# A change to a kernel

A Trainium2 kernel in Tile. Each change is traced through the code before it is run; then its result is given, and at the end why.

## The inputs

From the reference program:

~~~python
D_MODEL = 2048
BATCH = 1
SEQ = 256
DEPTH = 1
N_HEADS = 16
QK_NOPE_DIM = 128
ROPE_DIM = 64
V_HEAD_DIM = 128
Q_LORA_RANK = 512
KV_LORA_RANK = 512
MLA_WIDTH = N_HEADS * V_HEAD_DIM
CONV_WIDTH = D_MODEL
CONV_K = 3
ROPE_THETA = 10000.0
RMS_EPS = 1e-6
BLOCK_Q = 128
IN_SPLIT = [
    Q_LORA_RANK,
    KV_LORA_RANK,
    ROPE_DIM,
    MLA_WIDTH,
    CONV_WIDTH,
    CONV_WIDTH,
    CONV_WIDTH,
    CONV_WIDTH,
    D_MODEL,
    D_MODEL,
]
IN_TOTAL = sum(IN_SPLIT)
CHUNK = 64
N_META = 16
Q_BLOCK = 128
N_BRANCH = 2
BRANCH_WIDTH = D_MODEL // 2
HD_A = 128
H_A = BRANCH_WIDTH // HD_A
KV_A = H_A // 2
ROT_A = HD_A // 4
H_IDX = D_MODEL // 128
D_IDX = 64
ROT_IDX = D_IDX // 4
TOPK_MAX = 256
DK_B = 128
H_B = BRANCH_WIDTH // DK_B
DV_B = BRANCH_WIDTH // H_B
ROPE_THETA_2 = 500000.0
EPS = 1e-6
N_IN = sum(SPLIT_SIZES)
_drawn_inputs = setup_inputs
def setup_inputs(seed=0):
    out = dict(first_inputs(seed))
    for name, value in second_inputs(seed + 1).items():
        if name != "x":
            out[name + "_2"] = value
    return out
def setup_inputs(seed=0):
    import zlib
    import numpy as np
    out = dict(_drawn_inputs(seed))
    spreads = {}
    factors = {'q_a_norm_g': 8.0,
     'kv_a_norm_g': 8.0,
     'post_norm_g': 3.682,
     'hgrn_lb_logits_2': 8.0,
     'norm_g_2': 5.945,
     'q_norm_g_2': 8.0,
     'k_norm_g_2': 8.0,
     'idx_k_norm_g_2': 8.0,
     'hgrn_out_norm_g_2': 8.0}
    for name, (base, spread) in spreads.items():
        noise = np.random.default_rng([zlib.crc32(name.encode()), seed]).standard_normal(out[name].shape)
        drawn = base * np.exp(spread * noise) if base else spread * noise
        out[name] = __import__('jax').numpy.asarray(drawn.astype(out[name].dtype))
    for name, factor in factors.items():
        out[name] = (out[name] * factor).astype(out[name].dtype)
    return out
~~~

## The kernel

This version passes the check below. Parts that the changes do not touch are left out, as marked.

~~~python
from contextlib import ExitStack
import numpy as np
import concourse.bass as bass
import concourse.tile as tile
from concourse import mybir
import concourse._compat as _compat
def _warn_once_fixed(msg, *args, **kwargs):
    kwargs.pop("level", None)
    pass
_compat.warn_once_per_call_stack = _warn_once_fixed
_compat.log.warn_once_per_call_stack = _warn_once_fixed
try:
# ... lines 13 to 21 left out
OP = mybir.AluOpType
PSUM = bass.MemoryType.PSUM
EPS = 1e-6
T = 256
NM = 16
TK = T + NM
# ... lines 28 to 35 left out
    A = np.arange
# ... lines 37 to 122 left out
PLAN = _plan()
NCH = len(PLAN)
# ... lines 125 to 131 left out
_CST = {}
# ... lines 133 to 136 left out
NCST = _n
def _constants():
# ... lines 139 to 142 left out
    c[:, _CST["mask"]] = np.concatenate([causal, np.zeros((128, 128)), causal], axis=1)
# ... lines 144 to 146 left out
    tabs = np.zeros((4, 128, TK), np.float32)
    pos = np.arange(TK).astype(np.float32)
    for i, (rd, size) in enumerate(((32, 128), (16, 64))):
        inv = (500000.0 ** (-np.arange(0, rd, 2) / rd)).astype(np.float32)
        ang = inv[:, None] * pos[None]
        cs = np.ones((size, TK), np.float32)
        sn = np.zeros((size, TK), np.float32)
        cs[:rd] = np.tile(np.cos(ang), (2, 1))
        sn[:rd] = np.concatenate([-np.sin(ang), np.sin(ang)])
# ... lines 156 to 160 left out
        B = 1 << j
        t = np.array([b * 2 * B + B + o for b in range(64 // B) for o in range(B)])
        m = (s[:, None] // (2 * B) == t[None] // (2 * B)) & (s[:, None] % (2 * B) < B)
        lev[:, j] = np.tile(m, (1, 2))
# ... lines 165 to 175 stand in the diff
        self.done = {}
        self.credit = 0.0
        self.now = 0
    def add(self, cost, fn, *args, after=()):
        self.q.append((cost, fn, args, after))
    def mark(self, key):
        self.done[key] = self.now
    def pop(self, late=True):
        for n, (cost, fn, args, after) in enumerate(self.q[:8]):
            if all(k[1:] in self.done if k[0] == "~" else k in self.done and (late or self.done[k] < self.now)
                   for k in after):
                self.q.pop(n)
                self.credit -= cost
                fn(*args)
                self.mark((fn.__name__,) + args[:2])
                return True
        return False
    def run(self, budget):
        self.credit = min(self.credit + budget, budget)
        while self.credit > 0 and self.q and self.pop(False):
            pass
    def need(self, key):
        while key not in self.done:
            assert self.q and self.pop(), key
def body(ctx, tc, a):
    nc = tc.nc
    PE, V, A, G = nc.tensor, nc.vector, nc.scalar, nc.gpsimd
    const = ctx.enter_context(tc.tile_pool(name="const", bufs=1))
    wpool = ctx.enter_context(tc.tile_pool(name="weights", bufs=1))
    dpool = ctx.enter_context(tc.tile_pool(name="dram", bufs=1, space=bass.MemoryType.DRAM))
# ... lines 206 to 218 stand in the diff
        return ppool.tile([128, 512], F32, name="sd", tag="sd", bufs=3)
    vec = const.tile([128, NVEC], F32, name="vec")
    A.dma_start(vec, a["vec"])
    cst = const.tile([128, NCST], F32, name="cst")
# ... lines 223 to 228 stand in the diff
    ones = cst[:, _CST["ones"]]
    raw, hi, lo = {}, {}, {}
    RAW = 4
    state = {"live": 0}
# ... lines 233 to 262 stand in the diff
        def put(self, src, sl=slice(None), scale=None):
            if scale is None:
                A.activation(self.h[:, sl], src, AF.Copy)
                V.tensor_sub(self.l[:, sl], src, self.h[:, sl].bitcast(F32))
            else:
                A.activation(self.h[:, sl], src, AF.Copy, scale=scale)
                V.scalar_tensor_tensor(self.l[:, sl], src, scale, self.h[:, sl].bitcast(F32),
                                       op0=OP.mult, op1=OP.subtract)
            return self
    def mm3(ps, i, ws, x, xs, first, last):
        wh, wl = hi[i][:, ws], lo[i][:, ws]
        PE.matmul(ps, wh, x.h[:, xs], start=first, stop=False)
        PE.matmul(ps, wh, x.l[:, xs], start=False, stop=False)
        PE.matmul(ps, wl, x.h[:, xs], start=False, stop=last)
    def mm_full(i, xs_list, sl=slice(0, T), half=None):
        ps = acc_bank()[:, :sl.stop - sl.start]
        nk = len(xs_list)
        for k in range(nk):
            if k == nk // 2 and half is not None:
                half()
            mm3(ps, i, slice(128 * k, 128 * k + 128), xs_list[k], sl, k == 0, k == nk - 1)
        return ps
    def mm_cols(i, xs_list, o, ncol):
        ps = acc_bank()[:, :T]
        nk = len(xs_list)
        for k in range(nk):
            mm3(ps, i, slice(ncol * k + 128 * o, ncol * k + 128 * o + 128), xs_list[k], slice(0, T),
                k == 0, k == nk - 1)
        return ps
    def rsqrt(out, v, y, u):
        A.activation(y, v, AF.Sqrt)
        V.reciprocal(y, y)
        V.tensor_mul(u, v, y)
# ... lines 296 to 301 stand in the diff
    rr = {}
    def x_dma(k):
        xin[k] = fine()
        nc.sync.dma_start(xin[k], a["xT"][:, 256 * k:256 * k + 256])
    def x_split(k):
        H1.append(Split().put(xin[k], scale=vc("pre_g", k)))
# ... lines 308 to 354 stand in the diff
        V.tensor_scalar(ang, ang, inv, None, op0=OP.mult)
        n = fine()
        big = 1.5 * 2.0 ** 23
        V.tensor_scalar(n, ang, 1.0 / (2 * np.pi), None, op0=OP.mult)
        V.tensor_scalar(n, n, big, None, op0=OP.add)
        V.tensor_scalar(n, n, big, None, op0=OP.subtract)
        c1 = 6.28125
        c2 = 0.0019350051879882812
        c3 = 2 * np.pi - c1 - c2
        for c in (c1, c2, c3):
# ... lines 365 to 370 stand in the diff
        ab = fine()
        A.activation(ab, ang, AF.Abs)
        V.tensor_scalar(ab, ab, -1.0, float(np.pi / 2), op0=OP.mult, op1=OP.add)
        A.activation(rr["cos"], ab, AF.Sin)
# ... lines 375 to 409 stand in the diff
        V.stream_shuffle(t[rows], ps, _swap(half))
        if g is None:
            V.tensor_mul(t[rows], t[rows], s)
            V.tensor_mul(out, ps, c)
        else:
            V.scalar_tensor_tensor(t[rows], t[rows], gs, s, op0=OP.mult, op1=OP.mult)
            V.scalar_tensor_tensor(out, ps, g, c, op0=OP.mult, op1=OP.mult)
        V.tensor_add(out, out, t[rows])
# ... lines 418 to 420 left out
    def krope_scale():
        V.tensor_mul(kr["k"], kr["k"], rr["r1"])
    KN, QN, QR, VV, PT, ATT = {}, {}, {}, {}, {}, {}
    SM = {}
    def attn_s1(h):
        ps = side_bank()[:, :384]
        e, half = h // 2, slice(64 * (h % 2), 64 * (h % 2) + 64)
        for t, sl, n in ((0, slice(0, 128), 128), (1, slice(128, 384), 256)):
            PE.matmul(ps[:, sl], QN[h][:, 128 * t:128 * t + 128], KN[h][:, :n], start=True, stop=False)
            PE.matmul(ps[:, sl], QR[e][half, 128 * t:128 * t + 128], kr["k"][half, :n], start=False, stop=True)
        p, m, sm = wide(384), col(2), col(2)
# ... lines 432 to 443 left out
        if h % 2:
            del QR[e]
    def attn_s2(h):
        ps = side_bank()[:, :384]
        for j in range(3):
            PE.transpose(ps[:, 128 * j:128 * j + 128], SM[h][:, 128 * j:128 * j + 128], ident)
        PT[h] = wide(384)
        A.activation(PT[h], ps, AF.Copy)
        del SM[h]
    def attn_s3(h):
        ps = side_bank()[:, :T]
        c = slice(128 * (h % 2), 128 * (h % 2) + 128)
# ... lines 456 to 459 left out
        A.activation(ATT[h], ps, AF.Copy)
        del PT[h]
        if h % 2:
            del VV[0, h // 2], VV[1, h // 2]
    for n in range(20):
        if 0 <= n - 3 < 16:
            side.add(0.3, attn_s3, n - 3, after=[("attn_s2", n - 3)])
# ... lines 467 to 484 stand in the diff
        V.scalar_tensor_tensor(U[f], u[:, 0:T], vc("cw0", f), U[f], op0=OP.mult, op1=OP.add)
    def silu(ps, r, n=T):
        z, s = fine(n), fine(n)
        V.tensor_mul(z, ps, r)
# ... lines 489 to 496 left out
    YC, YA, ACC, MG, OG, XT = [], [], {}, [], [], []
    def b_gate(f, ps):
        V.tensor_mul(U[f], ps, U[f])
        V.tensor_mul(U[f], U[f], rr["r1"])
    def z_conv(f, ps):
        z = silu(ps, rr["r1"])
        V.tensor_mul(z, z, U.pop(f))
        YC.append(Split().put(z))
    def g_conv(f, ps):
        tmp["g"] = gate(ps, rr["r1"])
    def o_conv(f, ps):
        ACC[f] = fine()
        V.tensor_mul(ACC[f], ps, tmp.pop("g"))
    def z_mla(h, ps):
        z = silu(ps, rr["r1"])
        V.tensor_mul(z, z, ATT.pop(h))
        YA.append(Split().put(z))
    def o_mla(f, ps):
        g = tmp.pop("g")
        V.tensor_mul(g, ps, g)
        V.tensor_add(g, g, ACC.pop(f))
        MG.append(Split().put(g))
    def out1(f, ps, s):
        sq = fine()
        A.activation(sq, ps, AF.Square)
        og = fine()
        if f < 15:
            A.activation(og, ps, AF.Copy, scale=vc("post_g", f))
        else:
            V.tensor_scalar(og, ps, vc("post_g", f), None, op0=OP.mult)
        OG.append(og)
        if f == 0:
            tmp["ss"] = sq
        elif f < 15:
# ... lines 531 to 539 stand in the diff
        return s
    def x_reload(f):
        t = fine()
        A.dma_start(t, a["xT"][:, 256 * f:256 * f + 256])
        XT.append(t)
    H2 = []
    XS = slice(NM, TK)
    meta = {}
    tabs = []
    def meta_load():
        meta["T"] = fine()
        A.dma_start(meta["T"], a["metaT"])
    def tab_load():
        for i in range(4):
            t = fine(TK)
# ... lines 555 to 571 stand in the diff
        H2.append(s)
    def h2_scaled(q):
        for k in range(4 * q, 4 * q + 4):
            G.tensor_tensor(XT[k], XT[k], rr["s"], op=OP.mult)
    def h2_put(ks, scale=False):
        def low(k):
            V.scalar_tensor_tensor(H2[k].l[:, XS], OG[k], vc("g2", k), H2[k].h[:, XS].bitcast(F32),
                                   op0=OP.mult, op1=OP.subtract)
        last = None
        for k in ks:
            if scale:
                V.tensor_mul(XT[k], XT[k], rr["s"])
            V.tensor_add(OG[k], XT[k], OG[k])
            A.activation(H2[k].h[:, XS], OG[k], AF.Copy, scale=vc("g2", k))
            if last is not None:
                low(last)
            last = k
# ... lines 589 to 616 stand in the diff
        V.reciprocal(t, t)
        rr["sinv"] = t
    def x1_make(k0):
        for k in range(k0, k0 + 4):
            G.tensor_tensor(OG[k], OG[k], rr["sinv"], op=OP.mult)
            nc.sync.dma_start(x1_dram[:, 256 * k:256 * k + 256], OG[k])
            OG[k] = None
    def x1_load(f):
        OG[f] = fine()
        A.dma_start(OG[f], x1_dram[:, 256 * f:256 * f + 256])
    ki, QI, WI = {}, {}, {}
    def kiw_evac(ps):
        ki["k"], ki["w"], ki["sq"] = fine(TK), fine(T), fine(TK)
        A.activation(ki["sq"][:64], ps[:64], AF.Square)
# ... lines 631 to 652 stand in the diff
        WI["w"] = w
    def qi_evac(t, ps):
        QI[t] = fine()
        rotate(ps, 8, tabs[2][:, NM:], tabs[3][:, NM:], QI[t])
    NK0 = NM + 128
    BOTH = ((0, slice(0, NK0), NK0), (1, slice(NK0, NK0 + TK), TK))
    sel = {}
    def idx_head(h):
        ps = side_bank()[:, :NK0 + TK]
        half = slice(64 * (h % 2), 64 * (h % 2) + 64)
        for t, sl, n in BOTH:
            PE.matmul(ps[:, sl], QI[h // 2][half, 128 * t:128 * t + 128], ki["k"][half, :n], start=True, stop=True)
        r = wide(NK0 + TK)
        A.activation(r, ps, AF.Relu)
        w = WI["w"]
        if h == 0:
            sel["s"] = wide(NK0 + TK)
        for t, sl, n in BOTH:
            wc = w[:, 16 * t + h:16 * t + h + 1]
            if h == 0:
                V.tensor_scalar(sel["s"][:, sl], r[:, sl], wc, None, op0=OP.mult)
            else:
                V.scalar_tensor_tensor(sel["s"][:, sl], r[:, sl], wc, sel["s"][:, sl], op0=OP.mult, op1=OP.add)
        if h % 2:
            del QI[h // 2]
# ... lines 678 to 681 left out
    def sel_round(r):
        s = sel["s"]
        for t, sl, n in BOTH:
            m8 = col(8)
            V.max(m8, s[:, sl])
            V.match_replace(s[:, sl], m8, s[:, sl], TAKEN)
    def sel_pen():
        s = sel["s"]
        V.tensor_scalar(s, s, -2e38, NEG, op0=OP.is_gt, op1=OP.mult)
    KA, Q2, V2, VM2, OA, fq = {}, {}, {}, {}, {}, {}
    def ka_evac(h, ps):
# ... lines 693 to 707 stand in the diff
        rotate(ps, 16, tabs[0][:, NM:], tabs[1][:, NM:], Q2[h], T, vc("qn_g"), vc("qn_gs"))
    def q2_stat(h):
        ps = side_bank()[:, :2]
        for t in range(2):
# ... lines 712 to 718 stand in the diff
        V.tensor_scalar(c, c, 1.0 / 128, EPS, op0=OP.mult, op1=OP.add)
        rsqrt(c, c, col(16), col(16))
        for t in range(2):
            V.tensor_scalar(c[:, t:16:2], c[:, t:16:2], rr["R2c"][:, t:t + 1], DSA_SCALE, op0=OP.mult, op1=OP.mult)
        fq["n"] = col(16)
        V.tensor_scalar(fq["n"], c, -1.0, None, op0=OP.mult)
    def va_evac(g, ps):
        V2[g] = fine(TK)
        V.tensor_mul(V2[g], ps, rr["R2"])
    def to_rows(src, store, mstore, key, mcol):
        ps = side_bank()[:, :384]
        for j, c0 in enumerate((NM, NM + 128, 0)):
            PE.transpose(ps[:, 128 * j:128 * j + 128], src[:, c0:c0 + 128], ident)
        store[key] = fine()
        A.activation(store[key], ps[:, :256], AF.Copy)
        mk = (key // 2)
        if key % 2 == 0:
            mstore[mk] = fine(T, F32, NM)
        A.activation(mstore[mk][:, mcol:mcol + 128], ps[:NM, 256:384], AF.Copy)
# ... lines 738 to 741 left out
        ps = side_bank()[:, :NK0 + TK]
# ... lines 743 to 759 left out
    def dsa_2(h):
        p = PA.pop(h)
        ps, pm = side_bank()[:, :384], side_bank()[:, :256]
        for j, c0 in enumerate((NM, NK0 + NM, NK0 + NM + 128)):
            PE.transpose(ps[:, 128 * j:128 * j + 128], p[:, c0:c0 + 128], ident)
        for j, c0 in enumerate((0, NK0)):
            PE.transpose(pm[:, 128 * j:128 * j + 128], p[:, c0:c0 + 128], ident)
        w, wm = wide(384), fine(T, F32, NM)
        A.activation(w, ps, AF.Copy)
        A.activation(wm, pm[:NM], AF.Copy)
        PTA[h] = (w, wm)
    def dsa_3(h):
        w, wm = PTA.pop(h)
        g = h // 2
        ps = side_bank()[:, :T]
# ... lines 775 to 778 left out
        OA[h] = fine()
        A.activation(OA[h], ps, AF.Copy)
        if h % 2:
# ... lines 782 to 787 stand in the diff
        l0, l1 = vec[:, _VEC["lb0"]], vec[:, _VEC["lb1"]]
        m, e0, e1 = col(8), col(8), col(8)
        V.tensor_tensor(m, l0, l1, op=OP.max)
# ... lines 791 to 795 left out
        V.reciprocal(m, m)
        V.tensor_mul(e0, e0, m)
        V.tensor_scalar(e1, e0, -1.0, 1.0, op0=OP.mult, op1=OP.add)
        lb["l"], lb["o"] = e0, e1
    def fb_evac(h, ps):
        z = fine(TK)
        V.tensor_mul(z, ps, rr["R2"])
        A.activation(z, z, AF.Sigmoid)
        V.tensor_scalar(z, z, lb["o"][:, h:h + 1], lb["l"][:, h:h + 1], op0=OP.mult, op1=OP.add)
        FB[h] = z
    def qb_evac(h, ps):
        QB[h] = silu(ps, rr["R2x"])
    def ib_evac(h, ps):
        VB[h] = fine(TK)
        V.tensor_mul(VB[h], ps, rr["R2"])
# ... lines 811 to 843 left out
        ps = side_bank()
# ... lines 845 to 863 left out
        ps = side_bank()
# ... lines 865 to 881 left out
        ps = side_bank()
# ... lines 883 to 888 left out
    def hg_meta(p):
        hs = (2 * p, 2 * p + 1)
        for h in hs:
            ps = side_bank()[:NM, :T]
            PE.matmul(ps, KS[h][:, :NM], QB[h], start=True, stop=True)
            AM[h] = fine(T, F32, NM)
            A.activation(AM[h], ps, AF.Copy)
            del KS[h], QB[h], FB[h], TP[h]
    def hg_out(h):
        p = h // 2
        ps = side_bank()[:, :T]
        PE.matmul(ps, VBM[p][:, 128 * (h % 2):128 * (h % 2) + 128], AM.pop(h), start=True, stop=False,
                  skip_group_check=True)
        at, v = AT.pop(h), VB.pop(h)
# ... lines 903 to 906 left out
        OB[h] = fine()
        A.activation(OB[h], ps, AF.Copy)
        stat["o", h] = fine()
        A.activation(stat["o", h], ps, AF.Square)
# ... lines 911 to 925 stand in the diff
        if h not in Y2B:
            side.need(("ob_norm", h))
            Y2B[h] = Split().put(YB.pop(h))
    def zb_evac(h, ps):
        ZB[h] = silu(ps, rr["R2x"])
    def za_evac(h, ps):
        z = silu(ps, rr["R2x"])
        side.need(("dsa_3", h))
        V.tensor_mul(z, z, OA.pop(h))
        Y2A[h] = Split().put(z)
    G2 = {}
    def gate2(n, f, ps):
        G2[n, f] = gate(ps, rr["R2x"])
    def branch(n, f, ps):
        g = G2.pop((n, f))
# ... lines 941 to 943 left out
        else:
            V.tensor_add(g, g, ACC.pop(f))
            MG.append(Split().put(g))
    def out2(f, ps):
        y = OG[f]
        V.tensor_add(y, ps, y)
        eng = nc.sync if f % 2 else nc.scalar
# ... lines 951 to 971 stand in the diff
            add(0.4, va_rows, g, after=[("v_a", g)] + ([("~", "va_rows", g - 1)] if g % 2 else []))
        for n in range(11):
            if 0 <= n - 3 < 8:
                add(0.2, dsa_3, n - 3, after=[("dsa_2", n - 3), ("va_rows", (n - 3) // 2)])
            if 0 <= n - 1 < 8:
                add(0.4, dsa_2, n - 1, after=[("dsa_1", n - 1)])
            if n < 8:
                add(1.3, dsa_1, n, after=[("~", "sel_pen"), ("~", "q2_scale"), ("ka_scale", 3)])
        for p0 in (0, 2):
            for p in (p0, p0 + 1):
                for h in (2 * p, 2 * p + 1):
                    add(0.4, ib_rows, h, after=[("i_b", h)] + ([("~", "ib_rows", h - 1)] if h % 2 else []))
                add(3.0, hg_init, p, after=[("q_b", 2 * p + 1)])
            last = {p: [("hg_init", p)] for p in (p0, p0 + 1)}
            steps = [(1.4, hg_diag, ())] + [(1.5, hg_level, (j,)) for j in range(7)]
            steps += [(0.4, hg_cross, ()), (0.4, hg_meta, ())]
            for c, fn, args in steps:
                for p in (p0, p0 + 1):
                    add(c, fn, p, *args, after=last[p])
                    last[p] = [(fn.__name__, p) + args]
# ... lines 992 to 999 stand in the diff
            mm3(banks[o], i, slice(512 * k + 128 * o, 512 * k + 128 * o + 128), xs_list[4 * q + k], sl,
                q == 0 and k == 0, q == 3 and k == 3)
        for j in range(16):
            if q < 3:
                one(j % 4, j // 4)
            else:
                one(j // 4, j % 4)
    banks = None
# ... lines 1008 to 1015 stand in the diff
            if q == 0:
                for k in range(12, 16):
                    x_reload(k)
                h2_scaled(1)
                h2_put(range(4), True)
            if q < 3:
                h2_put(range(4 * q + 4, 4 * q + 8))
# ... lines 1023 to 1029 stand in the diff
            if key[1] == 0:
                banks = [acc_bank()[:, :T] for _ in range(4)]
            group(i, key[1], H1, [T] * 4, banks)
            if key[1] == 3:
                for t in range(4):
                    lora_evac(banks[t], "qa_g", t, QA, "qa")
        elif kind == "c_kv":
            lora_evac(mm_full(i, H1), "kva_g", key[1], KV, "kv")
        elif kind == "k_rope":
            krope_evac(mm_full(i, H1))
        elif kind in ("c_in", "c_gate", "b_gate", "z_conv", "g_conv", "z_mla", "g_mla"):
            fn = {"c_in": c_in, "c_gate": c_gate, "b_gate": b_gate, "z_conv": z_conv, "g_conv": g_conv,
                  "z_mla": z_mla, "g_mla": g_conv}[kind]
            fn(key[1], mm_full(i, H1))
        elif kind in ("kn", "qn", "qr"):
            src, r = (KV, "kv") if kind == "kn" else (QA, "qa")
            for o in range(4):
                ps = mm_cols(i, src, o, 512)
                if kind == "qr":
                    e = 4 * key[1] + o
                    QR[e] = fine()
                    rotate(ps, 16, rr["cq"], rr["sq"], QR[e])
# ... lines 1052 to 1055 left out
        elif kind == "v":
            g = key[1]
            for t in range(2):
# ... lines 1059 to 1065 left out
                for u in range(2):
                    VV[t, 2 * g + u] = fine()
                    A.activation(VV[t, 2 * g + u], ps[:, 256 * u:256 * u + 256], AF.Copy,
                                 scale=rr["kvc"][:, t:t + 1])
# ... lines 1070 to 1092 left out
        elif kind in ("k_a", "v_a", "f_b", "i_b"):
            {"k_a": ka_evac, "v_a": va_evac, "f_b": fb_evac, "i_b": ib_evac}[kind](
                key[1], mm_full(i, H2, slice(0, TK)))
        elif kind in ("q_i", "q2", "q_b", "z_a", "z_b"):
            {"q_i": qi_evac, "q2": q2_evac, "q_b": qb_evac, "z_a": za_evac, "z_b": zb_evac}[kind](
                key[1], mm_full(i, H2, XS))
        elif kind == "gate":
# ... lines 1100 to 1103 left out
        elif kind == "branch":
# ... lines 1105 to 1114 left out
        elif kind == "out2":
            out2(key[1], mm_full(i, MG))
        side.mark(key if isinstance(key, tuple) else (key,))
        del hi[i], lo[i]
# ... lines 1119 to 1133 stand in the diff
            f = key[1]
            if f == 0:
                meta_load()
            elif f == 1:
                lb_make()
# ... lines 1139 to 1146 stand in the diff
        side.run(2.8 - COST.get(kind, 0.5))
_ARRAYS = ("wts", "xT", "metaT", "pos", "vec", "cst", "tabs", "lev")
def _layout(i):
    g = {k: np.asarray(v) for k, v in i.items()}
# ... lines 1151 to 1153 left out
    wts = np.empty((NCH, 128, 2048), np.float32)
    for n, (_, w, r0, K, cols) in enumerate(PLAN):
        b = ws[w][r0:r0 + K][:, cols]
        wts[n] = b.reshape(K // 128, 128, len(cols)).transpose(1, 0, 2).reshape(128, 2048)
# ... lines 1158 to 1160 left out
    meta = g["meta_tokens_2"]
# ... lines 1162 to 1165 left out
    parts = [fm(g["pre_norm_g"], 16), fm(g["post_norm_g"], 16), fm(g["norm_g_2"][0], 16), fm(g["conv_w"][0], 16),
# ... lines 1167 to 1169 left out
    cst, tabs, lev = _constants()
# ... lines 1171 to 1194 left out
~~~

## The check

Each version is built for the chip and then run in the instruction-level simulator with its race detector on. The run must end, and the outputs must be finite and agree with the reference within bounds. A version can fail by a data race, a semaphore race, a deadlock, NaN or inf, wrong values, a read of memory that it has not written, or a refusal by the build. The simulator fills memory that was never written with NaN and refuses most reads of bytes that still belong to an earlier tile. Tile gives a tile its slot at its first write; tiles of one tag take their slots in the order in which the code first writes them, while other ready work may be reordered; a deadlock over slots is found when the kernel is built.

## Change 1, to the kernel above

~~~diff
--- before.py
+++ after.py
@@ -165,11 +165,11 @@
     return c, tabs, lev.reshape(128, 7 * 128)
 def _swap(half):
     return [(i + half) % (2 * half) if i < 2 * half else i for i in range(32)]
-COST = {"c_in": 0.4, "c_gate": 1.8, "kn": 1.4, "qn": 1.4, "qr": 7.0, "v": 0.0, "b_gate": 0.8, "z_conv": 1.6, "k_a": 1.8,
+COST = {"c_in": 0.0, "c_gate": 2.1, "kn": 1.4, "qn": 1.4, "qr": 7.0, "v": 0.0, "b_gate": 0.8, "z_conv": 1.6, "k_a": 1.8,
         "q_i": 1.6, "q2": 1.8, "v_a": 0.4, "i_b": 0.4, "f_b": 0.7, "q_b": 0.8, "z_b": 0.8, "z_a": 1.6, "gate": 0.4,
         "branch": 1.4, "out1": 0.0}
-NEEDS = {"c_in": [("row_stats",)], "k_rope": [("rope_tables",)], "kn": [("lora_sum", "kv")],
-         "qn": [("lora_sum", "qa")], "qr": [("q_tables",)], "v": [("kv_col",)]}
+NEEDS = {"c_gate": [("row_spread",)], "k_rope": [("rope_tables",)], "kn": [("lora_spread", "kv")],
+         "qn": [("lora_spread", "qa")], "qr": [("q_tables",)], "v": [("lora_sum", "kv")]}
 class _Side:
     def __init__(self):
         self.q = []
@@ -206,13 +206,14 @@
     fpool = ctx.enter_context(tc.tile_pool(name="fine", bufs=1))
     ppool = ctx.enter_context(tc.tile_pool(name="psum", bufs=1, space=PSUM))
     ctx.enter_context(tc.manual_schedule())
-    NFINE = 100
+    NFINE = 98
+    WARM = 9
     def fine(cols=T, dt=F32, rows=128):
         return fpool.tile([rows, cols], dt, name="f", tag="f", bufs=NFINE)
     def wide(cols):
         return fpool.tile([128, cols], F32, name="w", tag="w", bufs=5)
     def col(n, rows=128):
-        return fpool.tile([rows, n], F32, name="c", tag="c", bufs=8)
+        return fpool.tile([rows, n], F32, name="c", tag="c", bufs=20)
     def acc_bank():
         return ppool.tile([128, 512], F32, name="mm", tag="mm", bufs=5)
     def side_bank():
@@ -223,6 +224,11 @@
     eps = const.tile([128, 1], F32, name="eps")
     V.memset(eps, EPS)
     A.activation(const.tile([128, 1], F32, name="warm"), eps, AF.Copy)
+    warm = const.tile([128, 128], F32, name="warm_pe")
+    V.memset(warm, 0.0)
+    ps = side_bank()
+    for _ in range(WARM):
+        PE.matmul(ps[:, :128], warm, warm, start=True, stop=True)
     def vc(key, j=0, rows=128):
         return vec[:rows, _VEC[key].start + j:_VEC[key].start + j + 1]
     ident = cst[:, _CST["ident"]]
@@ -233,30 +239,42 @@
     loads = []
     def raw_tile(dt=F32):
         return wpool.tile([128, 2048], dt, name="raw", tag="raw", bufs=RAW)
-    def w_dma(i):
-        raw[i] = raw_tile()
-        nc.sync.dma_start(raw[i], a["wts"][i])
+    PARTS = {0: 4, 1: 4, 2: 2, 3: 2, 4: 2}
+    def w_part(i, p):
+        n = 2048 // PARTS.get(i, 1)
+        return slice(p * n, p * n + n)
+    def w_dma(i, p=0):
+        if p == 0:
+            raw[i] = raw_tile()
+        s = w_part(i, p)
+        nc.sync.dma_start(raw[i][:, s], a["wts"][i, :, s])
     def pump():
         while loads and state["live"] + loads[0][0] <= RAW:
             n, fn, args = loads.pop(0)
             state["live"] += n
             fn(*args)
-    def w_hi(i):
-        if i < NCH:
+    def hi_part(i, p):
+        if p == 0:
             hi[i] = wpool.tile([128, 2048], F32R, name="hi", tag="hi", bufs=4)
-            A.activation(hi[i], raw[i], AF.Copy)
-    def lo_part(i, p, n):
+        s = w_part(i, p)
+        A.activation(hi[i][:, s], raw[i][:, s], AF.Copy)
+    def lo_part(i, p):
         if p == 0:
             lo[i] = wpool.tile([128, 2048], F32R, name="lo", tag="lo", bufs=3)
-        s = slice(p * 2048 // n, (p + 1) * 2048 // n)
+        s = w_part(i, p)
         V.tensor_sub(lo[i][:, s], raw[i][:, s], hi[i][:, s].bitcast(F32))
-        if p == n - 1:
+        if p == PARTS.get(i, 1) - 1:
             del raw[i]
             state["live"] -= 1
             pump()
+    def w_hi(i):
+        if i < NCH:
+            for p in range(PARTS.get(i, 1)):
+                hi_part(i, p)
     def w_lo(i):
         if i < NCH:
-            lo_part(i, 0, 1)
+            for p in range(PARTS.get(i, 1)):
+                lo_part(i, p)
     class Split:
         def __init__(self, cols=T):
             self.h, self.l = fine(cols, F32R), fine(cols, F32R)
@@ -296,6 +314,23 @@
         V.tensor_mul(u, u, y)
         V.tensor_scalar(u, u, -0.5, 1.5, op0=OP.mult, op1=OP.add)
         V.tensor_mul(out, y, u)
+    def col_sums(ps, src, starts):
+        k = src.shape[0]
+        for j, c0 in enumerate(starts):
+            PE.matmul(ps[:, j:j + 1], src[:, c0:c0 + 128], ones[:k, 0:1], start=True, stop=True)
+    def diag(cols, n=T):
+        d = fine(n)
+        if n == T:
+            tiles = ((0, 0, 128), (1, 128, 128))
+        else:
+            tiles = ((0, 256, NM), (1, 128, 128), (2, 0, 128))
+        for j, c0, w in tiles:
+            V.tensor_scalar(d[:, c0:c0 + w], ident[:, 128 - w:], cols[:, j:j + 1], None, op0=OP.mult)
+        return d
+    def rows(d, n=T):
+        ps = side_bank()[:, :n]
+        PE.matmul(ps, ones, d, start=True, stop=True)
+        return ps
     side = _Side()
     H1, XR = [], []
     xin = {}
@@ -308,47 +343,46 @@
     def x_square(k):
         A.activation(xin[k], xin[k], AF.Square)
     def x_sum(k0):
-        V.tensor_add(xin[k0], xin[k0], xin[k0 + 1])
-        V.tensor_add(xin[k0 + 2], xin[k0 + 2], xin[k0 + 3])
-        V.tensor_add(xin[k0], xin[k0], xin[k0 + 2])
-        if k0:
-            V.tensor_add(xin[0], xin[0], xin[k0])
-    def w_dma_part(i, p, n):
-        if p == 0:
-            raw[i] = raw_tile()
-        s = slice(p * 2048 // n, (p + 1) * 2048 // n)
-        nc.sync.dma_start(raw[i][:, s], a["wts"][i, :, s])
-    for k in range(4):
-        loads += [(0, x_dma, (k,)), (1 if k == 0 else 0, w_dma_part, (0, k, 4))]
-    for p in range(2):
-        loads += [(0, x_dma, (4 + 2 * p,)), (0, x_dma, (5 + 2 * p,)), (1 - p, w_dma_part, (1, p, 2))]
+        for k in range(max(k0, 1), k0 + 4):
+            G.tensor_tensor(xin[0], xin[0], xin[k], op=OP.add)
     pos_i = fine(T, I32)
-    for q in (2, 3):
-        if q == 3:
-            loads += [(0, nc.sync.dma_start, (cst, a["cst"])),
-                      (0, nc.sync.dma_start, (pos_i, a["pos"].to_broadcast([128, T])))]
-        loads += [(0, x_dma, (4 * q + j,)) for j in range(4)] + [(1, w_dma, (q,))]
-    loads += [(1, w_dma, (i,)) for i in range(4, NCH)]
+    for q in range(4):
+        n = PARTS[q]
+        for p in range(n):
+            xs = [(0, x_dma, (4 * q + j,)) for j in range(4 * p // n, 4 * (p + 1) // n)]
+            w = [(1 if p == 0 else 0, w_dma, (q, p))]
+            loads += w + xs if q == 0 else xs + w
+    loads += [(1, w_dma, (4, 0)), (0, w_dma, (4, 1)), (1, w_dma, (5,)), (0, nc.sync.dma_start, (cst, a["cst"])),
+              (0, nc.sync.dma_start, (pos_i, a["pos"].to_broadcast([128, T])))]
+    loads += [(1, w_dma, (i,)) for i in range(6, NCH)]
     pump()
-    for i, parts in ((0, 4), (1, 2)):
-        hi[i] = wpool.tile([128, 2048], F32R, name="hi", tag="hi", bufs=4)
-        for p in range(parts):
-            for k in range(4 * i + 4 * p // parts, 4 * i + 4 * (p + 1) // parts):
+    for q in range(3):
+        n = PARTS[q]
+        for p in range(n):
+            if q == 0:
+                hi_part(q, p)
+            for k in range(4 * q + 4 * p // n, 4 * q + 4 * (p + 1) // n):
                 x_split(k)
-            s = slice(p * 2048 // parts, (p + 1) * 2048 // parts)
-            A.activation(hi[i][:, s], raw[i][:, s], AF.Copy)
-            lo_part(i, p, parts)
-    w_hi(2)
+            if q > 0:
+                hi_part(q, p)
+            lo_part(q, p)
+    X2 = (0, 128)
+    dg = {}
     def row_stats():
-        ps = side_bank()[:, :T]
-        PE.matmul(ps, ones, xin[0], start=True, stop=True)
+        ps = side_bank()[:, :2]
+        col_sums(ps, xin[0], X2)
         xin.clear()
-        v = fine()
+        v, u, rr["c1"], rr["c1sq"] = col(2), col(2), col(2), col(2)
         V.tensor_scalar(v, ps, 1.0 / 2048, EPS, op0=OP.mult, op1=OP.add)
+        rsqrt(rr["c1"], v, rr["c1sq"], u)
+        V.tensor_mul(rr["c1sq"], rr["c1"], rr["c1"])
+        dg["r1"] = diag(rr["c1"])
+    def row_spread():
+        ps = rows(dg.pop("r1"))
         rr["r1"], rr["r1sq"] = fine(), fine()
-        rsqrt(rr["r1"], v, fine(), fine())
-        A.activation(rr["r1sq"], rr["r1"], AF.Square)
-    def rope_tables():
+        A.activation(rr["r1"], ps, AF.Copy)
+        A.activation(rr["r1sq"], ps, AF.Square)
+    def rope_angle():
         inv = cst[:, _CST["inv"]]
         ang = fine()
         V.tensor_copy(ang, pos_i)
@@ -365,6 +399,9 @@
             V.scalar_tensor_tensor(ang, n, -c, ang, op0=OP.mult, op1=OP.add)
         V.tensor_scalar(ang, ang, float(np.float32(np.pi)) - 2.0 ** -21, -(float(np.float32(np.pi)) - 2.0 ** -21),
                         op0=OP.min, op1=OP.max)
+        rr["ang"] = ang
+    def rope_tables():
+        ang = rr.pop("ang")
         rr["sin"], rr["cos"] = fine(), fine()
         A.activation(rr["sin"], ang, AF.Sin)
         V.tensor_scalar(rr["sin"], rr["sin"], cst[:, _CST["sign"]], None, op0=OP.mult)
@@ -375,35 +412,33 @@
     QA, KV = [], []
     stat = {}
     def lora_evac(ps, gain, t, out, key):
-        s = Split().put(ps, scale=vc(gain, t))
+        s = Split()
         out.append(s)
+        A.activation(s.h, ps, AF.Copy, scale=vc(gain, t))
         sq = fine()
         A.activation(sq, ps, AF.Square)
+        V.scalar_tensor_tensor(s.l, ps, vc(gain, t), s.h.bitcast(F32), op0=OP.mult, op1=OP.subtract)
         if t == 0:
             stat[key] = sq
         else:
             V.tensor_add(stat[key], stat[key], sq)
     def lora_sum(key):
-        ps = side_bank()[:, :T]
-        PE.matmul(ps, ones, stat[key], start=True, stop=True)
-        stat[key] = ps
-        t = fine()
-        V.scalar_tensor_tensor(t, stat[key], 1.0 / 512, rr["r1sq"], op0=OP.mult, op1=OP.mult)
+        ps = side_bank()[:, :2]
+        col_sums(ps, stat.pop(key), X2)
+        t, u, c = col(2), col(2), col(2)
+        V.scalar_tensor_tensor(t, ps, 1.0 / 512, rr["c1sq"], op0=OP.mult, op1=OP.mult)
         V.tensor_scalar(t, t, EPS, None, op0=OP.add)
-        rsqrt(t, t, fine(), fine())
+        rsqrt(t, t, c, u)
+        V.tensor_mul(c, t, rr["c1"])
+        rr[key + "c"] = c
+        dg[key] = diag(c)
+    def lora_spread(key):
         rr[key] = fine()
-        V.tensor_mul(rr[key], t, rr["r1"])
-        del stat[key]
+        A.activation(rr[key], rows(dg.pop(key)), AF.Copy)
     def q_tables():
         rr["cq"], rr["sq"] = fine(), fine()
         V.tensor_mul(rr["cq"], rr["cos"], rr["qa"])
         V.tensor_mul(rr["sq"], rr["sin"], rr["qa"])
-    def kv_col():
-        ps = side_bank()[:, :2]
-        for t in range(2):
-            PE.matmul(ps[:, t:t + 1], rr["kv"][:, 128 * t:128 * t + 128], ident[:, 0:1], start=True, stop=True)
-        rr["kvc"] = col(2)
-        V.tensor_copy(rr["kvc"], ps)
     kr = {}
     def rotate(ps, half, c, s, out, n=T, g=None, gs=None, rows=slice(0, 128)):
         t = fine(n)
@@ -467,18 +502,19 @@
         if 0 <= n - 1 < 16:
             side.add(0.3, attn_s2, n - 1, after=[("attn_s1", n - 1)])
         if n < 16:
-            side.add(1.4, attn_s1, n, after=[("v", n // 4), ("kv_col",), ("krope_scale",)])
+            side.add(1.4, attn_s1, n, after=[("v", n // 4), ("lora_sum", "kv"), ("krope_scale",)])
     U = {}
     tmp = {}
     def c_in(f, ps):
         t = fine()
         A.activation(t, ps, AF.Copy)
-        V.tensor_mul(t, t, rr["r1sq"])
         tmp["ci"] = t
     def c_gate(f, ps):
         u = fine(T + 2)
         V.memset(u[:, 0:2], 0.0)
-        V.tensor_mul(u[:, 2:], ps, tmp.pop("ci"))
+        t = tmp.pop("ci")
+        V.tensor_mul(t, t, rr["r1sq"])
+        V.tensor_mul(u[:, 2:], ps, t)
         U[f] = fine()
         V.tensor_scalar(U[f], u[:, 2:], vc("cw2", f), None, op0=OP.mult)
         V.scalar_tensor_tensor(U[f], u[:, 1:T + 1], vc("cw1", f), U[f], op0=OP.mult, op1=OP.add)
@@ -531,9 +567,9 @@
             V.tensor_add(tmp["ss"], tmp["ss"], sq)
         else:
             PE.matmul(s, ones, sq, start=False, stop=True)
-            rr["v"], rr["s"] = fine(), fine()
+            rr["s"] = fine()
             A.activation(rr["s"], s, AF.Sqrt, scale=1.0 / 2048, bias=eps)
-            V.tensor_scalar(rr["v"], s, EPS / 2048, EPS * EPS, op0=OP.mult, op1=OP.add)
+            V.tensor_scalar(meta["eps"][:, NM:], s, EPS / 2048, EPS * EPS, op0=OP.mult, op1=OP.add)
     def out1_sum():
         s = side_bank()[:, :T]
         PE.matmul(s, ones, tmp.pop("ss"), start=True, stop=False)
@@ -555,17 +591,12 @@
             A.dma_start(t, a["tabs"][i])
             tabs.append(t)
     def meta_stats():
-        sq, v = fine(), col(NM)
+        sq = fine()
         A.activation(sq, meta["T"], AF.Square)
-        V.tensor_reduce(v, sq.rearrange("p (k t) -> p t k", t=NM), axis=mybir.AxisListType.X, op=OP.add)
-        meta["v"] = v
-    def meta_scale():
-        ps = side_bank()[:, :NM]
-        PE.matmul(ps, ones, meta["v"], start=True, stop=True)
-        v = col(NM)
-        V.tensor_scalar(v, ps, 1.0 / 2048, EPS, op0=OP.mult, op1=OP.add)
-        rr["R2"] = fine(TK)
-        rsqrt(rr["R2"][:, :NM], v, col(NM), col(NM))
+        meta["sum"], meta["eps"] = fine(TK), fine(TK)
+        V.tensor_reduce(meta["sum"][:, :NM], sq.rearrange("p (k t) -> p t k", t=NM), axis=mybir.AxisListType.X,
+                        op=OP.add)
+        V.memset(meta["eps"][:, :NM], EPS)
     def h2_meta(k):
         s = Split(TK)
         s.put(meta["T"][:, NM * k:NM * k + NM], slice(0, NM), scale=vc("g2", k))
@@ -589,28 +620,30 @@
         low(last)
     def h2_square(q):
         for k in range(4 * q, 4 * q + 4):
-            A.activation(XT[k], OG[k], AF.Square)
-            if k:
-                G.tensor_tensor(XT[0], XT[0], XT[k], op=OP.add)
-    def r2_scale():
-        ps = side_bank()[:, :T]
-        PE.matmul(ps, ones, XT[0], start=True, stop=True)
+            if k == 0:
+                A.activation(meta["sum"][:, NM:], OG[k], AF.Square)
+            else:
+                A.activation(XT[k], OG[k], AF.Square)
+                G.tensor_tensor(meta["sum"][:, NM:], meta["sum"][:, NM:], XT[k], op=OP.add)
+    K4 = (NM, NM + 128, 128, 0)
+    KEYS = slice(1, 4)
+    def r2_cols():
+        ps = side_bank()[:, :8]
+        col_sums(ps, meta.pop("sum"), K4)
+        e = meta.pop("eps")
+        for j, c0 in enumerate(K4):
+            PE.matmul(ps[:, 4 + j:5 + j], e[:, c0:c0 + 128], ident[:, 0:1], start=True, stop=True)
         XT.clear()
-        R2 = rr["R2"]
-        t = fine()
-        V.scalar_tensor_tensor(t, ps, 1.0 / 2048, rr.pop("v"), op0=OP.mult, op1=OP.add)
-        A.activation(t, t, AF.Sqrt)
-        V.reciprocal(R2[:, NM:], t)
-        rr["R2sq"] = fine(TK)
-        V.tensor_mul(rr["R2sq"], R2, R2)
-        rr["R2x"] = R2[:, NM:]
-    def r2_col():
-        ps = side_bank()[:, :2]
-        for t in range(2):
-            PE.matmul(ps[:, t:t + 1], rr["R2x"][:, 128 * t:128 * t + 128], ident[:, 0:1], start=True, stop=True)
-        rr["R2c"], rr["R2c2"] = col(2), col(2)
-        V.tensor_copy(rr["R2c"], ps)
+        v, u, rr["R2c"], rr["R2c2"] = col(4), col(4), col(4), col(4)
+        V.tensor_copy(u, ps[:, 4:])
+        V.scalar_tensor_tensor(v, ps[:, :4], 1.0 / 2048, u, op0=OP.mult, op1=OP.add)
+        rsqrt(rr["R2c"], v, rr["R2c2"], u)
         V.tensor_mul(rr["R2c2"], rr["R2c"], rr["R2c"])
+        dg["R2"] = diag(rr["R2c"][:, KEYS], TK)
+    def r2_rows():
+        rr["R2"] = fine(TK)
+        A.activation(rr["R2"], rows(dg.pop("R2"), TK), AF.Copy)
+        rr["R2x"] = rr["R2"][:, NM:]
     x1_dram = dpool.tile([128, 16 * T], F32, name="x1")
     def x1_inv():
         t = rr.pop("s")
@@ -631,22 +664,31 @@
         A.activation(ki["w"][64:80], ps[64:80, NM:], AF.Copy)
         rotate(ps[:64], 8, tabs[2][:64], tabs[3][:64], ki["k"][:64], TK, vc("ik_g", 0, 64), vc("ik_gs", 0, 64),
                slice(0, 64))
+    def key_cols(c, n, width):
+        r2 = rr["R2c"][:, KEYS][:, None, :].to_broadcast([128, n, 3])
+        sq = rr["R2c2"][:, KEYS][:, None, :].to_broadcast([128, n, 3])
+        v = c.rearrange("p (n t) -> p n t", t=3)
+        V.tensor_mul(v, v, sq)
+        V.tensor_scalar(c, c, 1.0 / width, EPS, op0=OP.mult, op1=OP.add)
+        rsqrt(c, c, col(3 * n), col(3 * n))
+        V.tensor_mul(v, v, r2)
+    def ki_cols():
+        ps = side_bank()[:, :3]
+        col_sums(ps, ki.pop("sq")[:64], K4[1:])
+        c = col(3)
+        V.tensor_copy(c, ps)
+        key_cols(c, 1, 64)
+        dg["ki"] = diag(c, TK)
     def ki_scale():
-        ps = side_bank()[:, :TK]
-        PE.matmul(ps, ones[:64], ki["sq"][:64], start=True, stop=True)
-        t = fine(TK)
-        V.scalar_tensor_tensor(t, ps, 1.0 / 64, rr["R2sq"], op0=OP.mult, op1=OP.mult)
-        V.tensor_scalar(t, t, EPS, None, op0=OP.add)
-        rsqrt(t, t, fine(TK), fine(TK))
-        V.tensor_mul(t, t, rr["R2"])
+        ps = rows(dg.pop("ki"), TK)
         k = ki["k"]
-        V.tensor_mul(k[:64], k[:64], t[:64])
+        V.tensor_mul(k[:64], k[:64], ps[:64])
         A.activation(k[64:], k[:64], AF.Copy)
     def wi_make():
         ps = side_bank()[:, :32]
         for t in range(2):
             PE.transpose(ps[:, 16 * t:16 * t + 16], ki["w"][64:80, 128 * t:128 * t + 128], ident[64:80, 64:80])
-        w = col(32)
+        w = const.tile([128, 32], F32, name="wi")
         for t in range(2):
             V.tensor_scalar(w[:, 16 * t:16 * t + 16], ps[:, 16 * t:16 * t + 16], rr["R2c2"][:, t:t + 1], IDX_SCALE,
                             op0=OP.mult, op1=OP.mult)
@@ -693,15 +735,18 @@
         KA[h], stat["k", h] = fine(TK), fine(TK)
         A.activation(stat["k", h], ps, AF.Square)
         rotate(ps, 16, tabs[0], tabs[1], KA[h], TK, vc("kn_g"), vc("kn_gs"))
+    def ka_cols():
+        ps = side_bank()[:, :12]
+        for h in range(4):
+            col_sums(ps[:, 3 * h:3 * h + 3], stat.pop(("k", h)), K4[1:])
+        c = col(12)
+        V.tensor_copy(c, ps)
+        key_cols(c, 4, 128)
+        rr["kac"] = c
+    def ka_diag(h):
+        dg["ka", h] = diag(rr["kac"][:, 3 * h:3 * h + 3], TK)
     def ka_scale(h):
-        sq = stat.pop(("k", h))
-        ps = side_bank()[:, :TK]
-        PE.matmul(ps, ones, sq, start=True, stop=True)
-        V.scalar_tensor_tensor(sq, ps, 1.0 / 128, rr["R2sq"], op0=OP.mult, op1=OP.mult)
-        V.tensor_scalar(sq, sq, EPS, None, op0=OP.add)
-        rsqrt(sq, sq, fine(TK), fine(TK))
-        V.tensor_mul(sq, sq, rr["R2"])
-        V.tensor_mul(KA[h], KA[h], sq)
+        V.tensor_mul(KA[h], KA[h], rows(dg.pop(("ka", h)), TK))
     def q2_evac(h, ps):
         Q2[h], fq[h] = fine(), fine()
         A.activation(fq[h], ps, AF.Square)
@@ -712,7 +757,7 @@
             PE.matmul(ps[:, t:t + 1], fq[h][:, 128 * t:128 * t + 128], ones[:, 0:1], start=True, stop=True)
         if h == 0:
             fq["c"] = col(16)
-        V.tensor_mul(fq["c"][:, 2 * h:2 * h + 2], ps, rr["R2c2"])
+        V.tensor_mul(fq["c"][:, 2 * h:2 * h + 2], ps, rr["R2c2"][:, :2])
         del fq[h]
     def q2_scale():
         c = fq["c"]
@@ -782,6 +827,7 @@
             del V2[g]
         if h % 4 == 3:
             del VM2[g // 2]
+    obs = {}
     FB, QB, VB, VBM, KS, TP, AT, AX, AM, OB, ZB = ({} for _ in range(11))
     lb = {}
     def lb_make():
@@ -911,15 +957,21 @@
         if h % 2:
             del AX[p], VBM[p]
     def ob_stat(h):
-        ps = side_bank()[:, :T]
-        PE.matmul(ps, ones, stat["o", h], start=True, stop=True)
-        V.tensor_scalar(stat["o", h], ps, 1.0 / 128, EPS, op0=OP.mult, op1=OP.add)
+        if h % 4 == 0:
+            obs[h // 4] = col(8)
+        ps = side_bank()[:, :2]
+        col_sums(ps, stat.pop(("o", h)), X2)
+        V.tensor_scalar(obs[h // 4][:, 2 * (h % 4):2 * (h % 4) + 2], ps, 1.0 / 128, EPS, op0=OP.mult, op1=OP.add)
+    def ob_cols(g):
+        c = obs[g]
+        rsqrt(c, c, col(8), col(8))
+    def ob_diag(h):
+        dg["ob", h] = diag(obs[h // 4][:, 2 * (h % 4):2 * (h % 4) + 2])
     Y2A, Y2B, YB = {}, {}, {}
     def ob_norm(h):
-        t = stat.pop(("o", h))
-        A.activation(t, t, AF.Sqrt)
-        V.reciprocal(t, t)
-        V.scalar_tensor_tensor(t, OB.pop(h), vc("hg"), t, op0=OP.mult, op1=OP.mult)
+        ps = rows(dg.pop(("ob", h)))
+        t = OB.pop(h)
+        V.scalar_tensor_tensor(t, t, vc("hg"), ps, op0=OP.mult, op1=OP.mult)
         V.tensor_mul(t, t, ZB.pop(h))
         YB[h] = t
     def y_split(h):
@@ -951,21 +1003,25 @@
         eng.dma_start(a["out"][:, 256 * f:256 * f + 256], y)
     def plan_second():
         add = side.add
-        add(2.8, r2_scale, after=[("kiq", 3)])
-        add(5.5, ki_scale, after=[("r2_scale",)])
-        add(0.3, r2_col, after=[("r2_scale",)])
-        add(0.3, wi_make, after=[("r2_col",)])
-        add(1.7, x1_inv, after=[("r2_scale",)])
+        add(2.0, r2_cols, after=[("kiq", 3)])
+        add(0.2, r2_rows, after=[("r2_cols",)])
+        add(2.0, ki_cols, after=[("r2_cols",)])
+        add(0.6, ki_scale, after=[("ki_cols",)])
+        add(0.3, wi_make, after=[("r2_cols",)])
+        add(1.7, x1_inv, after=[("r2_cols",)])
         for k in range(0, 16, 4):
             add(0.1, x1_make, k, after=[("~", "x1_inv")])
+        add(2.0, ka_cols, after=[("r2_cols",)] + [("k_a", h) for h in range(4)])
         for h in range(4):
-            add(5.5, ka_scale, h, after=[("r2_scale",), ("k_a", h)])
+            add(0.4, ka_diag, h, after=[("ka_cols",)])
+        for h in range(4):
+            add(0.5, ka_scale, h, after=[("ka_diag", h)])
         for h in range(16):
             add(0.6, idx_head, h, after=[("ki_scale",), ("wi_make",), ("q_i", 7)] + ([("~", "idx_head", h - 1)] if h else []))
         add(0.2, sel_bound, after=[("~", "idx_head", 15)])
         for h in range(8):
             add(1.2, sel_round, h, after=[("~", "sel_bound",)] + ([("~", "sel_round", h - 1)] if h else []))
-            add(0.2, q2_stat, h, after=[("q2", h), ("r2_col",)] + ([("~", "q2_stat", 0)] if h else []))
+            add(0.2, q2_stat, h, after=[("q2", h), ("r2_cols",)] + ([("~", "q2_stat", 0)] if h else []))
         add(0.8, q2_scale, after=[("~", "q2_stat", h) for h in range(8)])
         add(0.4, sel_pen, after=[("~", "sel_round", 7)])
         for g in range(4):
@@ -992,8 +1048,12 @@
             for h in range(2 * p0, 2 * p0 + 4):
                 add(0.6, hg_out, h, after=[("hg_meta", h // 2), ("ib_rows", 2 * (h // 2) + 1)])
             for h in range(2 * p0, 2 * p0 + 4):
-                add(0.3, ob_stat, h, after=[("hg_out", h)])
-                add(2.8, ob_norm, h, after=[("ob_stat", h), ("z_b", h)])
+                add(0.2, ob_stat, h, after=[("hg_out", h)])
+            add(1.5, ob_cols, p0 // 2, after=[("~", "ob_stat", h) for h in range(2 * p0, 2 * p0 + 4)])
+            for h in range(2 * p0, 2 * p0 + 4):
+                add(0.4, ob_diag, h, after=[("~", "ob_cols", p0 // 2)])
+            for h in range(2 * p0, 2 * p0 + 4):
+                add(0.9, ob_norm, h, after=[("ob_diag", h), ("z_b", h)])
     def group(i, q, xs_list, widths, banks):
         def one(o, k):
             sl = slice(0, widths[o]) if widths[o] == TK or xs_list[0].h.shape[1] == T else slice(NM, TK)
@@ -1008,8 +1068,8 @@
     for i, (key, _, _, _, _) in enumerate(PLAN):
         kind = key if isinstance(key, str) else key[0]
         side.now = i
-        if kind == "q_a" and key[1] < 2:
-            for k in range(4 * key[1] + 8, 4 * key[1] + 12):
+        if kind == "q_a" and key[1] == 0:
+            for k in range(12, 16):
                 x_split(k)
         if kind == "kiq":
             q = key[1]
@@ -1023,7 +1083,8 @@
             if q < 2:
                 h2_scaled(q + 2)
         w_hi(i + 3)
-        w_lo(i + 2)
+        if i > 0:
+            w_lo(i + 2)
         for k in NEEDS.get(kind, ()):
             side.need(k)
         if kind == "q_a":
@@ -1119,15 +1180,19 @@
         if kind == "q_a":
             for k in range(4 * key[1], 4 * key[1] + 4):
                 x_square(k)
+            x_sum(4 * key[1])
             if key[1] == 3:
-                side.q[:0] = [(1.9, x_sum, (4 * j,), [("q_a", 3)]) for j in range(4)] + [
-                    (4.0, row_stats, (), [("x_sum", 12)]),
-                    (4.5, lora_sum, ("qa",), [("~", "row_stats"), ("c_kv", 1)]),
-                    (3.8, rope_tables, (), [("q_a", 3)]),
-                    (4.5, lora_sum, ("kv",), [("~", "row_stats"), ("c_kv", 3)]),
-                    (0.8, q_tables, (), [("~", "lora_sum", "qa"), ("~", "rope_tables")]),
-                    (0.2, kv_col, (), [("lora_sum", "kv"), ("c_in", 3)]),
-                    (0.4, krope_scale, (), [("k_rope",), ("~", "row_stats")])]
+                side.q[:0] = [
+                    (2.2, row_stats, (), [("c_kv", 1)]),
+                    (0.2, row_spread, (), [("row_stats",)]),
+                    (3.0, rope_angle, (), [("~", "row_spread")]),
+                    (1.0, rope_tables, (), [("rope_angle",)]),
+                    (2.2, lora_sum, ("qa",), [("row_stats",)]),
+                    (0.2, lora_spread, ("qa",), [("lora_sum", "qa")]),
+                    (2.2, lora_sum, ("kv",), [("row_stats",), ("c_kv", 3)]),
+                    (0.2, lora_spread, ("kv",), [("lora_sum", "kv")]),
+                    (0.8, q_tables, (), [("~", "lora_spread", "qa"), ("~", "rope_tables")]),
+                    (0.4, krope_scale, (), [("k_rope",), ("~", "row_spread")])]
         elif kind == "kiq":
             h2_square(key[1])
         elif kind == "out1":
@@ -1139,8 +1204,6 @@
                 lev_load()
             elif f == 4:
                 meta_stats()
-            elif f == 5:
-                meta_scale()
             if 5 <= f < 13:
                 h2_meta(2 * f - 10)
                 h2_meta(2 * f - 9)
~~~

### Trace

1. The hunks, in order.
   - `COST`/`NEEDS`: new budgets and names (`row_spread`, `lora_spread`). `kv_col` goes.
   - Pools: `NFINE` 100→98, tag `c` 8→20, `warm_pe` [128,128], and nine matmuls into an `sd` bank.
   - Weights: `PARTS`, with `w_dma`, `hi_part` and `lo_part` by part.
   - Helpers `col_sums`, `diag`, `rows`.
   - Prologue: load order, three chunks split ahead, and `x_sum` on GpSimd.
   - Row and lora statistics go to columns.
   - `c_in`/`c_gate`: the `r1sq` multiply moves.
   - `out1`/`meta_stats`/`r2_cols`/`r2_rows`: `meta["sum"]`, `meta["eps"]` replace `rr["v"]` and `XT[0]`.
   - `ki`, `ka`, `q2`, `ob` statistics go to columns, and the queues follow.

2. Space. The fine slot is at least TK·4 = 1088 B, so two fewer give back 2176 B. Tag `c` at the old maximum `col(32)` = 128 B grows by at most 12·128 = 1536 B. `warm_pe` adds 512 and `wi` 128. The growth is at most 2176 B, which the two slots cover.

3. Weight stream: does a chunk wait on itself? The prologue starts chunks 0–3, with live = 4, and all 16 x loads precede chunk 4. `lo_part(0,3)` runs `del raw[i]`, live 3, then `pump()` issues (4,0) and (4,1). The end of lo 1 issues 5, then `cst` and `pos`. The end of lo 2 issues 6. Trip i=0 does `w_hi(3)` (fourth of 4 hi slots) and no lo, since lo 0–2 fill the 3 slots. Trip 1 does `w_hi(4)` and `w_lo(3)` after `del hi[i], lo[i]` of trip 0. Trip 4 needs raw[7], pumped when lo 3 finished in trip 1. No cycle appears.

4. Is `cst` read before its load in code order? The warm matmuls read only `warm`, which `V.memset(warm, 0.0)` writes. `x_split` reads `vec`. `ones` and `ident` first serve in `row_stats`, after the prologue issued the load.

5. x sums. `x_split` covers 0–11 in the prologue and 12–15 at q_a 0, before any `x_square`. `x_sum(0)` adds k = 1..3, later calls four each, the last 12..15; all land in xin[0], itself squared. `row_stats` waits for `("c_kv", 1)`. GpSimd works in SBUF, lane by lane, so the cross-core warning the Trainium skill's GPSIMD page gives is not met: each core reads its own partitions.

6. Does `diag` then `rows` restore token order? For T: columns 0:128 and 128:256 get ident times the column, and the ones product yields c[t]. For TK: `KEYS` selects starts 144, 128, 0. Tile 0 writes d[:,256:272] from ident[:,112:128]; partition 112 of start 144 is token 256. Tile 1 is 128..255, tile 2 is 0..127. All 272 columns are written and correctly placed. `R2c[:, :2]` has starts 16 and 144, the x tokens, as `q2_stat` and `wi_make` want.

7. PSUM bits: several `start=True` columns share one bank. By the Trainium skill's PSUM page `first_mm` clears bits, not data, and each column is a single matmul that accumulates nothing, so earlier columns survive. In `r2_cols` columns 0–3 hold sums and 4–7 hold eps.

8. eps and sum. `meta_stats` at f=4 writes `sum[:, :NM]` and `eps[:, :NM]`. out1 f=15 writes `eps[:, NM:]`. `h2_square` k=0 writes `sum[:, NM:]`, later k add to it. Every byte exists before `r2_cols`, which waits on kiq 3. The matmul with `ident[:, 0:1]` takes row 0 of eps, equal on all partitions. The value is ps/2048 + eps, as before.

9. Vector operands: are there two PSUM inputs anywhere? `r2_cols` copies `ps[:, 4:]` to u first. `ka_scale`, `ki_scale`, `ob_norm` and `lora_sum` take one PSUM input each. `key_cols` copies first. In `rsqrt` the aliases hold: `lora_sum` uses out = v = t, and v is last read before `out` is written. `row_stats` uses c1sq as scratch, then overwrites it.

10. `key_cols`: `ka_cols` lays columns out as 3h+j and the view "(n t)" with t=3 matches. sum·R2², /width, +EPS, rsqrt, ·R2 equals the old formula. The broadcast views step 0 over n, and the partition dim stays first.

11. Names. `rr["kvc"]` now comes from `rr[key + "c"]`, and "v" needs `("lora_sum", "kv")`. `r1` and `r1sq` come from `row_spread`, needed by `c_gate`. `b_gate` and `z_conv` need `U[f]`, made there, so they follow. `R2sq` has no printed reader left. `rows` is shadowed only inside `rotate`, which does not call it.

12. `R2` arrives later: `r2_rows` needs `r2_cols` from an earlier trip. If the four k_a follow at once (budget 1.0 each), `r2_cols` runs after kiq 3 + 1, leaving credit −1; the next run has 0, and the third pops `r2_rows`. The first reader of R2 would be `va_evac` or `fb_evac`. The plan's order is left out; `ka_evac`, `qi_evac` and `q2_evac` do not read R2. The verdict cannot rest on that order.

13. Queue window of 8: `ka_cols`, four `ka_diag` and four `ka_scale` are nine entries, so `idx_head` can wait until k_a 3. That is a delay, since k_a depends on nothing queued. For ob: `ob_stat(0)` creates `obs[0]`; `hg_out(0)` is ahead of `hg_out(1)` with the same conditions, so `ob_stat(0)` goes first. Likewise 4 before 5. `ob_cols` waits for all four.

14. Slots of tag `c`: kept at once at most c1, c1sq, qac, kvc, R2c, R2c2, kac, two obs, fq c and n, two of lb: 13, plus a few temporaries, under 20. Fine: `sum` and `eps` hold one more than old `R2` during out1 5–14; diag tiles replace the squares they come from (four for ka, four for ob), and several TK temporaries go. With 98 slots a full total is not formable, because the `x_reload` lines are partly left out. A slot wait there is possible but not shown to close a cycle.

15. Warm bank: nine matmuls on one engine write `ps[:, :128]`, nothing reads it, and the tile is one of three `sd` slots. `ps` holds no later reader.

16. Weighing: no printed line gives a fault. The riskiest new access is the 272-column `diag`, closed by `KEYS` matching the tile starts. Remaining doubt lies in the fine slots at 98 and in the unseen order before the first R2 reader. The forecast is a pass.

Verdict before the run: it passes the check (chance of passing: 75 in 100).

### Result

The version passed the check.

## Why change 1 passed

A near version was refused by the build:

~~~text
ValueError: Not enough space for pool "fine" with 116.875 kb per partition, max_allocated=0 in MemoryType.SB. There was 115.375 kb per partition left
  Pool allocated at kernel.py:206
  line 1253, in kernel: with ExitStack() as ctx:
~~~

From that version to this one:

~~~diff
--- before.py
+++ after.py
@@ -207,5 +207,5 @@
     ppool = ctx.enter_context(tc.tile_pool(name="psum", bufs=1, space=PSUM))
     ctx.enter_context(tc.manual_schedule())
-    NFINE = 100
+    NFINE = 98
     WARM = 9
     def fine(cols=T, dt=F32, rows=128):
@@ -689,5 +689,5 @@
         for t in range(2):
             PE.transpose(ps[:, 16 * t:16 * t + 16], ki["w"][64:80, 128 * t:128 * t + 128], ident[64:80, 64:80])
-        w = col(32)
+        w = const.tile([128, 32], F32, name="wi")
         for t in range(2):
             V.tensor_scalar(w[:, 16 * t:16 * t + 16], ps[:, 16 * t:16 * t + 16], rr["R2c2"][:, t:t + 1], IDX_SCALE,
~~~

The place nearest to breaking was SBUF space in pool "fine", which holds tags `f`, `w` and `c`. The build's rule comes from the message: the pool's slots must fit in what the other pools leave.

The refused size adds up exactly from the code. `NFINE = 100` slots of 272·4 = 1088 B are 108800 B. Five `w` slots of 416·4 = 1664 B are 8320 B. Twenty `c` slots, each sized by `w = col(32)` at 128 B, are 2560 B. The sum, 119680 B, is 116.875 kb, against 115.375 kb left.

`NFINE = 98` takes off 2176 B. On its own (not run) that gives 117504 B, or 114.75 kb, which fits. Moving the weights to `const.tile([128, 32], F32, name="wi")` costs 128 B there, leaving 115.25 kb. The largest printed `c` tile is then `col(16)`, 64 B, so `c` takes 1280 B and the pool likely 116224 B, or 113.5 kb. The move alone (not run) would likely give 115.625 kb and still not fit.

For values, the riskiest line is `tiles = ((0, 256, NM), (1, 128, 128), (2, 0, 128))`. It matches `K4[1:]`, starts 144, 128 and 0, so all 272 columns are written in token order.

On a chip. No chip run of this version is shown, and a pass in the simulator leaves that open.

The trace in hindsight. Step 2 decided the space question. Its growth bound, 1536 + 512 + 128 = 2176 B, equals the 2·1088 = 2176 B given back, so the bound closes with nothing to spare. The real growth is likely smaller, because `c` slots shrink once `col(32)` leaves the tag.

Steps 6, 8 and 10 closed the value risks. Three details are false, without effect on the verdict. Step 11 says `rows` is shadowed only inside `rotate`, but `fine`, `col` and `vc` also have a parameter named `rows`; none of them calls it. Step 9 says `key_cols` copies first, but the copy out of PSUM is the `V.tensor_copy(c, ps)` in its callers `ki_cols` and `ka_cols`. Step 1 lists `q2` among the statistics that go to columns, but `q2_stat` already wrote columns, and its hunk only narrows `rr["R2c2"]` to `[:, :2]`.

Step 12 rested on the left-out plan order, and step 14 left the number of fine slots in use open. The pass settles both for this build: 98 slots caused no deadlock, and `R2` was present at its first reader.

To carry over. When a change raises a tag's `bufs`, multiply the new count by the largest tile under that tag and add up the whole pool in bytes. One wide tile, such as `col(32)` here, sets the size of every slot.
